# A change to a kernel

A Trainium2 kernel in raw Bass. Each change is traced through the code before it is run; then its result is given, and at the end why.

## The inputs

From the reference program:

~~~python
D_MODEL = 1024
BATCH = 1
SEQ = 256
DEPTH = 1
HEAD_DIM = 64
ROPE_THETA = 10000.0
NORM_EPS = 1e-6
NEG_INF = -1e30
NSA_HEADS = 8
NSA_KV_HEADS = 2
NSA_GROUP = NSA_HEADS // NSA_KV_HEADS
CMP_BLOCK = 32
CMP_STRIDE = 16
SLC_BLOCK = 64
SLC_TOPN = 16
WINDOW = 512
SLC_QBLOCK = 64
WIN_QBLOCK = 128
DSA_HEADS = 8
DSA_KV_RANK = 128
IDX_HEADS = 8
IDX_DIM = 64
DSA_TOPK = 256
DSA_QBLOCK = 128
PEER_HEADS = 8
PEER_KEYS = 128
PEER_EXPERTS = PEER_KEYS * PEER_KEYS
PEER_KEY_DIM = 128
PEER_HALF = PEER_KEY_DIM // 2
PEER_TOPK = 16
PEER_CHUNK = 128
NSA_Q_DIM = NSA_HEADS * HEAD_DIM
NSA_KV_DIM = NSA_KV_HEADS * HEAD_DIM
DSA_Q_DIM = DSA_HEADS * HEAD_DIM
IDX_Q_DIM = IDX_HEADS * IDX_DIM
IN_SPLITS = (NSA_Q_DIM, NSA_KV_DIM, NSA_KV_DIM, NSA_KV_DIM, NSA_KV_DIM, NSA_KV_DIM, NSA_KV_DIM,
             3 * NSA_HEADS, DSA_Q_DIM, DSA_KV_RANK, IDX_Q_DIM, IDX_DIM, IDX_HEADS, 2 * D_MODEL)
D_IN = sum(IN_SPLITS)
kernel_name = "hybrid_nsa_dsa_peer_adaln_block"
def setup_inputs(seed: int = 0) -> dict:
    key = jax.random.key(seed)
    ks = jax.random.split(key, 24)
    L, D = DEPTH, D_MODEL
    nrm = lambda k, shape, std: jax.random.normal(k, shape, jnp.float32) * std
    gain = lambda k, shape: 1.0 + 0.05 * jax.random.normal(k, shape, jnp.float32)
    return {
        "x": nrm(ks[0], (BATCH, SEQ, D), 1.0),
        "c": nrm(ks[1], (BATCH, D), 1.0),
        "ada_w": nrm(ks[2], (L, D, 6 * D), 0.5 * D ** -0.5),
        "ada_b": nrm(ks[3], (L, 6 * D), 0.01),
        "norm1_g": gain(ks[4], (L, D)),
        "w_in": nrm(ks[5], (L, D, D_IN), D ** -0.5),
        "cmp_pos": nrm(ks[6], (L, CMP_BLOCK, HEAD_DIM), 0.1),
        "cmp_w1_k": nrm(ks[7], (L, CMP_BLOCK, HEAD_DIM, HEAD_DIM), (CMP_BLOCK * HEAD_DIM) ** -0.5),
        "cmp_w2_k": nrm(ks[8], (L, HEAD_DIM, HEAD_DIM), HEAD_DIM ** -0.5),
        "cmp_w1_v": nrm(ks[9], (L, CMP_BLOCK, HEAD_DIM, HEAD_DIM), (CMP_BLOCK * HEAD_DIM) ** -0.5),
        "cmp_w2_v": nrm(ks[10], (L, HEAD_DIM, HEAD_DIM), HEAD_DIM ** -0.5),
        "kv_norm_g": gain(ks[11], (L, DSA_KV_RANK)),
        "w_uk": nrm(ks[12], (L, DSA_KV_RANK, HEAD_DIM), DSA_KV_RANK ** -0.5),
        "w_uv": nrm(ks[13], (L, DSA_KV_RANK, HEAD_DIM), DSA_KV_RANK ** -0.5),
        "w_br_nsa": nrm(ks[14], (L, NSA_Q_DIM, D), NSA_Q_DIM ** -0.5),
        "w_br_dsa": nrm(ks[15], (L, DSA_Q_DIM, D), DSA_Q_DIM ** -0.5),
        "w_out": nrm(ks[16], (L, D, D), D ** -0.5),
        "norm2_g": gain(ks[17], (L, D)),
        "peer_wq": nrm(ks[18], (L, D, PEER_HEADS * PEER_KEY_DIM), D ** -0.5),
        "peer_subkeys": nrm(ks[19], (L, PEER_HEADS, 2, PEER_KEYS, PEER_HALF), PEER_HALF ** -0.5),
        "peer_u": nrm(ks[20], (L, PEER_EXPERTS, D), D ** -0.5),
        "peer_v": nrm(ks[21], (L, PEER_EXPERTS, D), 0.5),
        "final_g": gain(ks[22], (D,)),
    }
def setup_inputs(seed=0):
    import zlib
    import numpy as np
    out = dict(_drawn_inputs(seed))
    spreads = {}
    factors = {'ada_b': 4.758,
     'norm1_g': 4.893,
     'cmp_pos': 7.117,
     'cmp_w1_k': 3.693,
     'cmp_w2_k': 3.697,
     'kv_norm_g': 8.0,
     'norm2_g': 3.009}
    for name, (base, spread) in spreads.items():
        noise = np.random.default_rng([zlib.crc32(name.encode()), seed]).standard_normal(out[name].shape)
        drawn = base * np.exp(spread * noise) if base else spread * noise
        out[name] = jnp.asarray(drawn.astype(out[name].dtype))
    for name, factor in factors.items():
        out[name] = (out[name] * factor).astype(out[name].dtype)
    return out
~~~

## The kernel

This version passes the check below. Parts that the changes do not touch are left out, as marked.

~~~python
from contextlib import ExitStack
import concourse.bass as bass
import numpy as np
from concourse import mybir
F32 = mybir.dt.float32
F32R = mybir.dt.float32r
I32 = mybir.dt.int32
U32 = mybir.dt.uint32
ALU = mybir.AluOpType
ACT = mybir.ActivationFunctionType
AX = mybir.AxisListType
P = 128
D = 1024
KT = D // P
T = 256
TT = T // P
DH = 64
HALF = DH // 2
HEADS = 8
# ... lines 20 to 23 left out
NCMP = T // CMP_STEP - 1
TOPK_DSA = min(256, T // 4)
KEYS = 128
# ... lines 27 to 46 left out
for _n, _w in (("c", KT), ("ada_b", 6 * KT), ("g1", KT), ("g2", KT), ("gf", KT), ("kvg", 1)):
    PAR[_n] = (_at, _at + _w)
    _at += _w
# ... lines 50 to 63 stand in the diff
WCOLS = KT * 512
QI, QD, QN = 0, 8, 16
# ... lines 66 to 71 left out
        c, tt = ROPES[r]
# ... lines 73 to 78 left out
    for tt in range(TT):
        jobs.append(("ckv", tt))
    for tt in range(TT):
# ... lines 82 to 86 left out
BRANCHES = (("slc", QN, KS, 1), ("win", QN, KW, 2), ("dsa", QD, KD, None))
UNITS = [(b, tt, hp) for tt in range(TT) for b in range(3) for hp in range(HEADS // 2)]
# ... lines 89 to 101 stand in the diff
OLD = [max((i for i in range(g) if SLOT[i] == SLOT[g]), default=None) for g in range(STEPS)]
SHARE = 6
ON_DVE = [v for v in range(FIRST_STEPS) if v % SHARE == SHARE // 2]
ON_PE = [v for v in range(STEPS) if v not in ON_DVE]
# ... lines 106 to 113 stand in the diff
    with ExitStack() as ctx:
        def sb(name, cols, parts=P, dt=F32):
# ... lines 116 to 124 left out
        mod = sb("mod", 6 * KT)
        scale1 = sb("scale1", KT)
        scale2 = sb("scale2", KT)
        silu = sb("silu", 3 * KT)
        ones = sb("ones", P)
# ... lines 130 to 138 left out
        def param(name):
            return par[:, PAR[name][0]:PAR[name][1]]
# ... lines 141 to 146 left out
        hT = tiles(arena[:, at:at + KT * T], KT)
# ... lines 148 to 151 left out
        q2T = tiles(arena[:, at + D:at + 2 * D], KT)
        sq2 = tiles(arena[:, at + 2 * D:at + 3 * D], KT)
        g2diag = arena[:, at:at + D]
        h2row = [extra[:, 11 * D:12 * D], arena[:, at + 3 * D:at + 4 * D]]
# ... lines 156 to 164 left out
        gates = [tiles(arena[:, at + tt * 16 * P:at + (tt + 1) * 16 * P], 16) for tt in range(TT)]
        sub = [arena[:, at + tt * 2048:at + (tt + 1) * 2048].rearrange("p (s n) -> p s n", n=KEYS) for tt in range(TT)]
# ... lines 167 to 173 left out
        rope_a = scr[:, 1088:1600]
        rope_b = scr[:, 1600:2112]
# ... lines 176 to 194 left out
        h2 = hT
# ... lines 196 to 201 left out
        skT = arena[:, 3 * WCOLS - D:3 * WCOLS]
# ... lines 203 to 221 left out
        weight = tk[:, at + STEPS:at + 2 * STEPS]
# ... lines 223 to 238 left out
        o_nsa = [ring[:, 3072 + i * 512:3072 + (i + 1) * 512] for i in range(2)]
        o_dsa = [rope_a, rope_b]
# ... lines 241 to 247 stand in the diff
        w1_in, w2_in, out_done = sem("w1_in"), sem("w2_in"), sem("out_done")
        w_in = [sem(f"w_in{s}") for s in range(WSLOTS)]
# ... lines 250 to 254 left out
        root_ready, h_ready, ada_done = sem("root_ready"), sem("h_ready"), sem("ada_done")
        ada_first, ada_summed, x_scaled = sem("ada_first"), sem("ada_summed"), sem("x_scaled")
        z_done, z_read, zv_ready, zk_ready = sem("z_done"), sem("z_read"), sem("zv_ready"), sem("zk_ready")
# ... lines 258 to 261 left out
        blk_ready, hid_done, hid_in, tanh_done = sem("blk_ready"), sem("hid_done"), sem("hid_in"), sem("tanh_done")
# ... lines 263 to 267 left out
        fill_done, fill_out = sem("fill_done"), sem("fill_out")
        o_ready, ot_done, ot_ready = sem("o_ready"), sem("ot_done"), sem("ot_ready")
        gates_ready, br_done, merged_ready = sem("gates_ready"), sem("br_done"), sem("merged_ready")
        mo_done, x1_ready, sq2_ready = sem("mo_done"), sem("x1_ready"), sem("sq2_ready")
        ssq2_ready, root2_ready, h2_ready = sem("ssq2_ready"), sem("root2_ready"), sem("h2_ready")
        h2_scaled = sem("h2_scaled")
        q2_done, q2_ready, sub_done, sub_ready = sem("q2_done"), sem("q2_ready"), sem("sub_done"), sem("sub_ready")
        top_ready, gate_exp, eid_ready = sem("top_ready"), sem("gate_exp"), sem("eid_ready")
        h2row_done, x1row_done, x1row_out = sem("h2row_done"), sem("x1row_done"), sem("x1row_out")
        h2row_out = sem("h2row_out")
        g2diag_ready, g2row_done, g2row_out = sem("g2diag_ready"), sem("g2row_done"), sem("g2row_out")
        g2_ready = sem("g2_ready")
# ... lines 280 to 282 left out
        def chunk(eng, kind, m):
            n = CHUNK_NO[kind, m]
            eng.wait_ge(w_in[SLOT_OF[n]], 16 * (USE_OF[n] + 1))
            return wslot[SLOT_OF[n]]
        def piece(eng, kind, m, j=0):
            n = LATE_NO[kind, m, j]
            eng.wait_ge(late_in[n % LSLOTS], 16 * (n // LSLOTS + 1))
# ... lines 290 to 297 stand in the diff
        def _(sp):
            sp.dma_start(par[:, :], A["par"]).then_inc(par_in, 16)
            sp.dma_start(x3, A["x"].rearrange("(k p) t -> p k t", p=P)).then_inc(x_in, 16)
            for n, (kind, m) in enumerate(LOADS):
                if BEFORE[n] is not None:
                    old, i = LOADS[BEFORE[n]]
                    sp.wait_ge(*{"ada": (ada_summed, i + 1), "win": (z_done, 2 * i + 2), "gate": (fill_done, 4 * i + 4)}[old])
# ... lines 305 to 310 left out
                sp.dma_start(dst, src).then_inc(w_in[SLOT_OF[n]], 16)
# ... lines 312 to 326 stand in the diff
            for n in range(TT + 1):
                sp.wait_ge(y_ready, n + 1)
                tt, half = (0, slice(0, D)) if n == 0 else (1, slice((n - 1) * 512, n * 512))
                sp.dma_start(out[tt * P:(tt + 1) * P, half], x2[tt][:, half]).then_inc(out_done, 16)
            sp.wait_ge(out_done, 16 * (TT + 1))
        @block.tensor
        def _(pe):
            def ada(m):
                pe.wait_ge(ada_summed, m + 1)
                if m < 4:
                    for c in range(4):
                        for i in range(2):
                            last = nc.tensor.matmul(B[7][:, 4 * m + c:4 * m + c + 1], ada_part[m % 2][i][:, c * P:(c + 1) * P],
                                                    ones[:, 0:1], start=(i == 0), stop=(i == 1))
# ... lines 341 to 347 stand in the diff
                for k in range(KT):
                    pe.wait_ge(ready, k + 1)
                    last = nc.tensor.matmul(B[bank][:, 0:T], ones[:, :], src[:, k, :], start=(k == 0), stop=(k == KT - 1))
# ... lines 351 to 355 left out
            def project(c, pos):
                w = chunk(pe, "win", c)[:, 0:KT * CHUNK_COLS[c]].rearrange("p (k n) -> p k n", k=KT)
                for tt in range(TT):
                    n = 2 * pos + tt
                    if pos in (2, 3):
                        pe.wait_ge(z_read, n - 3)
# ... lines 362 to 369 left out
            def job(n):
# ... lines 371 to 387 left out
                else:
                    tt, = what
# ... lines 390 to 395 stand in the diff
            for n in range(0, 4):
# ... lines 397 to 404 left out
            pe.wait_ge(w2_in, 48)
# ... lines 406 to 411 stand in the diff
                for l in range(CMP_LEN // 2):
                    last = nc.tensor.matmul(B[7][0:DH, 320 + 64 * v:320 + 64 * v + 2 * NCMP], w1[:, l, :], blk[:, v, l, :],
                                            start=(l == 0), stop=(l == CMP_LEN // 2 - 1))
            last.then_inc(hid_done, 1)
            for n in range(first_qn, len(JOBS)):
                job(n)
            for q in range(8):
                tt, hp = divmod(q, 4)
                ns = (tt + 1) * P
# ... lines 421 to 441 stand in the diff
            gate(1)
            pe.wait_ge(cmpkv_ready, 2)
            pe.wait_ge(relu_done, 8)
            for tt in range(TT):
                for h in range(HEADS):
# ... lines 447 to 450 left out
            for tt in range(TT):
                pe.wait_ge(pc_ready, tt + 1)
                nc.tensor.transpose(B[2 + tt][0:HEADS * NCMP, 0:P], pc[:, tt, :], ident).then_inc(pct_done, 1)
# ... lines 454 to 513 left out
            def branch(tt, m):
# ... lines 515 to 525 left out
                last.then_inc(br_done, 1)
            def mix_out(tt, m):
# ... lines 528 to 531 left out
                for k in range(KT):
# ... lines 533 to 543 stand in the diff
                    pe.wait_ge(q2_ready, KT * tt + m - 1)
                for k in range(KT):
                    if m == 0:
                        pe.wait_ge(h2_ready, KT * tt + k + 1)
# ... lines 548 to 563 stand in the diff
                return last
# ... lines 565 to 572 left out
                last.then_inc(v_used, 1)
# ... lines 574 to 598 stand in the diff
                if g - 1 in PE_NO:
                    value_step(g - 1)
                if g - BEHIND - 2 in UNIT_AT:
                    unit_transposes(UNIT_AT[g - BEHIND - 2])
                if g - 2 * BEHIND - 2 in UNIT_AT:
                    unit_output(UNIT_AT[g - 2 * BEHIND - 2])
                if g == AT_OT:
                    turn_outputs(1)
                if AT_BR <= g < AT_BR + 2 * KT and (g - AT_BR) % 2 == 0:
                    branch(1, (g - AT_BR) // 2)
# ... lines 609 to 630 stand in the diff
                    for half in range(2):
                        last = nc.tensor.matmul(B[half][:, :], ones[:, :], g2diag[:, half * 512:(half + 1) * 512],
# ... lines 633 to 635 left out
        def _(pool):
            for g in range(STEPS):
                if g in (0, 4):
# ... lines 639 to 648 stand in the diff
                elif old is not None:
                    pool.wait_ge(v_added, DVE_NO[old] + 1)
# ... lines 651 to 653 left out
        def _(act):
            steps = [0]
            def link(ins):
                steps[0] += 1
                ins.then_inc(act_step, 1)
                act.wait_ge(act_step, steps[0])
# ... lines 660 to 664 left out
            nc.scalar.activation(silu[:, KT:2 * KT], param("c"), ACT.Exp, scale=-1.0).then_inc(cexp, 1)
# ... lines 666 to 668 left out
            def ada_start(m):
                w = chunk(act, "ada", m).rearrange("p (k n) -> p k n", k=KT)
                if m >= 2:
                    act.wait_ge(ada_done, m - 1)
# ... lines 673 to 678 left out
            nc.scalar.activation(rstd[:, :], B[0][:, 0:T], ACT.Sqrt, bias=eps[:, 0:1], scale=1.0 / D).then_inc(root_ready, 1)
            for m in range(1, 4):
                ada_start(m)
            for k in range(KT):
                act.wait_ge(x_scaled, k + 1)
                nc.scalar.activation(hT[:, k, :], hT[:, k, :], ACT.Identity, bias=mod[:, k:k + 1]).then_inc(h_ready, 1)
# ... lines 685 to 703 left out
            for tt in range(TT):
                act.wait_ge(z_done, 4 + tt + 1)
                nc.scalar.activation(zv[:, tt, :], B[tt][:, :], ACT.Copy).then_inc(zv_ready, 1)
# ... lines 707 to 712 left out
            for n in range(8, len(JOBS)):
# ... lines 714 to 734 stand in the diff
                nc.scalar.activation(pc[:, tt, :], pc[:, tt, :], ACT.Exp, scale=DH ** -0.5).then_inc(cexp_done, 1)
            gate_copy(2)
            for tt in range(TT):
                act.wait_ge(pct_done, tt + 1)
                nc.scalar.activation(pcT[tt][0:HEADS * NCMP, :], B[2 + tt][0:HEADS * NCMP, 0:P], ACT.Copy).then_inc(pct_ready, 1)
# ... lines 740 to 748 left out
            def unit_pt(u):
# ... lines 750 to 753 left out
                nc.scalar.activation(pT[u % 2][:, 0:n], B[2 + u % 2][:, 0:n], ACT.Copy).then_inc(pt_ready, 1)
            def turn_copies(tt):
                for b in range(2):
                    act.wait_ge(ot_done, 2 * tt + b + 1)
                    nc.scalar.activation(oT[:, b, :, :], B[b][:, :].rearrange("p (k t) -> p k t", k=4), ACT.Copy).then_inc(ot_ready, 1)
# ... lines 759 to 762 left out
            def square2(tt, k):
                act.wait_ge(x1_ready, KT * tt + k + 1)
                nc.scalar.activation(sq2[:, k, :], x3[:, k, tt * P:(tt + 1) * P], ACT.Square).then_inc(sq2_ready, 1)
            def root2(tt):
                act.wait_ge(ssq2_ready, tt + 1)
                nc.scalar.activation(rstd[:, tt * P:(tt + 1) * P], B[2][:, 0:P], ACT.Sqrt, bias=eps[:, 0:1],
                                     scale=1.0 / D).then_inc(root2_ready, 1)
            def shift2(tt, k):
                h = h2[:, k, tt * P:(tt + 1) * P]
                act.wait_ge(h2_scaled, KT * tt + k + 1)
                nc.scalar.activation(h, h, ACT.Identity, bias=mod[:, 3 * KT + k:3 * KT + k + 1]).then_inc(h2_ready, 1)
# ... lines 774 to 789 stand in the diff
                if u >= 1:
                    unit_pt(u - 1)
                if u < EACH:
                    gate_copy(UNIT_GATE[u])
            act.wait_ge(fill_out, 16)
# ... lines 795 to 799 left out
                square2(0, k)
# ... lines 801 to 814 stand in the diff
                if v % BLOCK == 0:
                    act.wait_ge(w_ready, v // BLOCK + 1)
                if v in DVE_NO:
                    nc.scalar.activation(amount[:, v:v + 1], gel[:, v:v + 1], ACT.Copy, scale=weight[:, v:v + 1]).then_inc(amount_ready, 1)
                    return
                link(nc.scalar.activation(amount[:, v:v + 1], gel[:, v:v + 1], ACT.Copy, scale=weight[:, v:v + 1]))
# ... lines 821 to 823 left out
                nc.scalar.activation(diag[i % DIAGS], ident, ACT.Identity, scale=amount[:, v:v + 1]).then_inc(diag_ready, 1)
# ... lines 825 to 831 stand in the diff
                if g - BEHIND in UNIT_AT:
                    unit_exp(UNIT_AT[g - BEHIND])
                if g - 2 * BEHIND - 2 in UNIT_AT:
                    unit_pt(UNIT_AT[g - 2 * BEHIND - 2])
# ... lines 836 to 839 left out
                if AT_OUT <= g - BEHIND < AT_OUT + 2 * KT and (g - BEHIND - AT_OUT) % 2 == 0:
                    square2(1, (g - BEHIND - AT_OUT) // 2)
                if g == AT_SSQ + BEHIND:
                    root2(1)
                if g == AT_SSQ + BEHIND + 2:
                    for k in range(KT):
# ... lines 846 to 853 stand in the diff
                    for tt in range(TT):
                        act.wait_ge(x1row_done, tt + 1)
                        nc.scalar.activation(x1row[tt], BB[tt][:, :], ACT.Copy).then_inc(x1row_out, 1)
                if g == AT_G2ROW - 1:
                    act.wait_ge(g2_ready, 1)
                    for k in range(KT):
                        nc.scalar.activation(g2diag[:, k * P:(k + 1) * P], ident, ACT.Identity,
                                             scale=mod[:, 5 * KT + k:5 * KT + k + 1]).then_inc(g2diag_ready, 1)
                if g == AT_G2ROW + 1:
                    act.wait_ge(g2row_done, 1)
                    nc.scalar.activation(g2row, BB[0][:, :], ACT.Copy).then_inc(g2row_out, 1)
# ... lines 865 to 874 left out
        def _(dve):
            steps = [0]
            V = nc.vector
            def link(ins):
                steps[0] += 1
                ins.then_inc(dve_step, 1)
                dve.wait_ge(dve_step, steps[0])
            V.memset(eps[:, :], EPS)
            V.memset(ones[:, :], 1.0).then_inc(const_set, 1)
            dve.wait_ge(cexp, 1)
            link(V.tensor_scalar(silu[:, KT:2 * KT], silu[:, KT:2 * KT], 1.0, None, ALU.add))
            link(V.reciprocal(silu[:, 2 * KT:3 * KT], silu[:, KT:2 * KT]))
# ... lines 887 to 899 stand in the diff
                    dve.wait_ge(dve_step, summed[m, k - 2])
                if k < 2:
                    ins = V.tensor_scalar(acc, w, silu[:, k:k + 1], None, ALU.mult)
                else:
                    ins = V.scalar_tensor_tensor(acc, w, silu[:, k:k + 1], acc, ALU.mult, ALU.add)
                ins.then_inc(dve_step, 1)
                steps[0] += 1
                summed[m, k] = steps[0]
                if k == KT - 1:
                    dve.wait_ge(dve_step, steps[0])
                    V.tensor_tensor(ada_buffer(m, 0), ada_buffer(m, 0), acc, ALU.add).then_inc(ada_summed, 1)
            def ada_rest(m):
# ... lines 912 to 923 left out
                ins.then_inc(ada_summed, 1)
# ... lines 925 to 930 left out
            dve.wait_ge(ada_done, 4)
            link(V.tensor_tensor(mod[:, 0:2 * KT], B[7][:, 0:2 * KT], param("ada_b")[:, 0:2 * KT], ALU.add))
            link(V.tensor_scalar(scale1[:, :], mod[:, KT:2 * KT], 1.0, None, ALU.add))
            link(V.tensor_tensor(scale1[:, :], scale1[:, :], param("g1"), ALU.mult))
            for k in range(KT):
                V.scalar_tensor_tensor(hT[:, k, :], x3[:, k, :], scale1[:, k:k + 1], rstd[:, :], ALU.mult, ALU.mult).then_inc(x_scaled, 1)
            def rope(r):
# ... lines 938 to 960 left out
                else:
                    last.then_inc(z_read, 1)
                    read[0] += 1
                    dve.wait_ge(z_read, read[0])
                if r >= 2:
                    dve.wait_ge(job_done, 1 + max(j for j, w in enumerate(JOBS) if w[0] == "rope" and w[1] == r - 2))
                V.tensor_tensor(rq[r % 2][:, 0:cols], rope_a[:, 0:cols], rope_b[:, 0:cols], ALU.add).then_inc(roped, 1)
# ... lines 968 to 1040 left out
            rows = HEADS * NCMP
# ... lines 1042 to 1044 left out
            for tt in range(TT):
                dve.wait_ge(cs_done, tt + 1)
                s = pc[:, tt, :].rearrange("p (h n) -> p h n", h=HEADS)
                add = table("cmp_add").rearrange("p (a n) -> p a n", a=TT)[:, tt, :].unsqueeze(1).to_broadcast([P, HEADS, NCMP])
# ... lines 1049 to 1066 left out
            def finish(g):
# ... lines 1068 to 1073 left out
                if b == 2:
                    V.tensor_tensor(o_dsa[tt].rearrange("p (h f) -> p h f", h=HEADS), o,
                                    r.unsqueeze(2).to_broadcast([P, HEADS, DH]), ALU.mult).then_inc(o_read, 1)
                    dve.wait_ge(o_read, g + 1)
                else:
                    link(V.tensor_tensor(r, r, gate3[:, tt, :, BRANCHES[b][3]], ALU.mult))
                    V.tensor_tensor(otmp.rearrange("p (h f) -> p h f", h=HEADS), o,
                                    r.unsqueeze(2).to_broadcast([P, HEADS, DH]), ALU.mult).then_inc(o_read, 1)
# ... lines 1082 to 1110 left out
            def merge(tt, i):
                dve.wait_ge(br_done, KT * tt + 2 * i + 2)
# ... lines 1113 to 1116 left out
                V.tensor_tensor(hT[:, 2 * i:2 * i + 2, tt * P:(tt + 1) * P], both[:, :, 0, :], both[:, :, 1, :],
                                ALU.add).then_inc(merged_ready, 1)
                dve.wait_ge(merged_ready, 4 * tt + i + 1)
            def residual(tt, m):
                dve.wait_ge(mo_done, KT * tt + m + 1)
                x = x3[:, m, tt * P:(tt + 1) * P]
                V.scalar_tensor_tensor(x, B[m % 2][:, 0:P], mod[:, 2 * KT + m:2 * KT + m + 1], x, ALU.mult, ALU.add).then_inc(x1_ready, 1)
# ... lines 1124 to 1130 left out
            for u in range(EACH):
# ... lines 1132 to 1134 left out
                for m, k in UNIT_ADA[u]:
                    ada_step(m, k)
                if u >= 6 and (u - 6) % 4 == 0:
# ... lines 1138 to 1147 stand in the diff
                select(1, 2 * i + 1)
                merge(0, i)
# ... lines 1150 to 1164 left out
            def next8of(values, indices, works):
# ... lines 1166 to 1168 left out
                    dve.wait_ge(dve_step, done[i])
                    last = mark(V.max_index(indices[i][:, 8:16], values[i][:, 8:16], works[i]))
# ... lines 1171 to 1177 stand in the diff
                next8of([vals[:, i, :] for i in range(2)], [idx[:, i, :] for i in range(2)], iwork)
                V.tensor_copy(idxf[:, 1, :], idx[:, 1, :])
                link(V.tensor_scalar(idxf[:, 0, :], idx[:, 0, :], float(KEYS), None, ALU.mult))
# ... lines 1181 to 1189 left out
            def pairs_best(b):
                best8of([cand[:, 0, :]], [top], [place], [cwork])
                next8of([top], [place], [cwork])
                V.tensor_tensor(weight[:, b * BLOCK:(b + 1) * BLOCK], top, top[:, 0:1].to_broadcast([P, TOPK]),
                                ALU.subtract).then_inc(top_ready, 1)
# ... lines 1195 to 1204 left out
            def expert_sums(b, lo, hi):
# ... lines 1206 to 1208 left out
                V.tensor_copy(expert[:, b * BLOCK + lo:b * BLOCK + hi], eid[:, lo:hi]).then_inc(eid_ready, 1)
                dve.wait_ge(eid_ready, b + 2 if b else 1 + lo // 4)
            def normalize(b):
                w = weight[:, b * BLOCK:(b + 1) * BLOCK]
                dve.wait_ge(gate_exp, b + 1)
# ... lines 1214 to 1216 left out
            def dot(g):
                if g % FIRST_HALF == 0:
                    dve.wait_ge(h2row_out, g // FIRST_HALF + 1)
                dve.wait_ge(uv_in[SLOT[g]], 16 * (USE[g] + 1))
                row = uv_slot[SLOT[g]][:, 0:D]
                V.tensor_tensor_reduce(out=row, in0=row, in1=h2row[g // FIRST_HALF], scale=1.0, scalar=0.0,
                                       op0=ALU.mult, op1=ALU.add, accum_out=dots[:, g:g + 1]).then_inc(u_used, 1)
# ... lines 1224 to 1229 left out
            def value_sum(v):
# ... lines 1231 to 1235 left out
                else:
                    dve.wait_ge(v_added, i)
                    V.scalar_tensor_tensor(e_sum, row, amount[:, v:v + 1], e_sum, ALU.mult, ALU.add).then_inc(v_added, 1)
# ... lines 1239 to 1247 left out
            for g in range(STEPS):
# ... lines 1249 to 1271 left out
                if g - 3 * BEHIND - 2 in UNIT_AT and UNIT_AT[g - 3 * BEHIND - 2] % 4 == 3:
                    finish(UNIT_AT[g - 3 * BEHIND - 2] // 4)
                    if UNIT_AT[g - 3 * BEHIND - 2] == len(UNITS) - 1:
                        heads_done(1)
                if AT_BR <= g - 2 - BEHIND < AT_BR + 2 * KT and (g - 2 - BEHIND - AT_BR) % 4 == 0:
                    merge(1, (g - 2 - BEHIND - AT_BR) // 4)
                if AT_OUT <= g - BEHIND < AT_OUT + 2 * KT and (g - BEHIND - AT_OUT) % 2 == 0:
# ... lines 1279 to 1291 stand in the diff
                    dve.wait_ge(g2row_out, 1)
                    dve.wait_ge(x1row_out, TT)
                    link(V.tensor_tensor(x2[0], acc[0][:, :], e_sum, ALU.add))
                    link(V.tensor_tensor(x2[0], x2[0], g2row, ALU.mult))
                    V.tensor_tensor(x2[0], x2[0], x1row[0], ALU.add).then_inc(x2_ready, 1)
# ... lines 1297 to 1300 left out
            for lo, hi in ((0, 512), (512, D)):
                link(V.tensor_tensor(x2[1][:, lo:hi], acc[1][:, lo:hi], g2row[:, lo:hi], ALU.mult))
                V.tensor_tensor(x2[1][:, lo:hi], x2[1][:, lo:hi], x1row[1][:, lo:hi], ALU.add).then_inc(x2_ready, 1)
            dve.wait_ge(sq3_ready, 3)
            V.tensor_tensor(ssum[:, 3:4], ssum[:, 1:2], ssum[:, 2:3], ALU.add).then_inc(sq3_ready, 1)
# ... lines 1306 to 1330 left out
    source = {"br": lambda m, j: tiles(w_br[j], slice(0, D // 2), slice(256 * m, 256 * (m + 1))),
              "out": lambda m, j: tiles(w_out, every, slice(P * m, P * (m + 1))),
              "wq": lambda m, j: tiles(peer_wq, every, slice(P * m, P * (m + 1))),
              "ada": lambda m, j: tiles(ada_w, slice(256 * j, 256 * (j + 1)), slice(512 * m, 512 * (m + 1)))}
# ... lines 1335 to 1378 left out
~~~

## The check

Each version is built for the chip and then run in the instruction-level simulator with its race detector on. The run must end, and the outputs must be finite and agree with the reference within bounds. A version can fail by a data race, a semaphore race, a deadlock, NaN or inf, wrong values, a read of memory that it has not written, or a refusal by the build. The simulator fills memory that was never written with NaN and refuses most reads of bytes that still belong to an earlier tile. The race detector takes semaphore waits and drains, with what follows from them, as order. Queue order serves between TensorE's matmuls and transposes, except in the row-tile case below; on another engine it does not order a compute instruction's write after an earlier compute instruction's read, whatever the distance. It also counts as data races, when nothing orders them, two engines on one PSUM bank and 32-partition quadrant, reads included; two matmuls from different row tiles of one tiling mode into one bank and quadrant; and two Pool instructions in which different Q7 cores both read or both write the same 16 partitions, the cores being counted from each operand's start partition. A wait on an engine's compute instruction covers its earlier compute instructions. Most reads of SBUF or PSUM bytes last written under another tensor's name are refused, padding included.

## Change 1, to the kernel above

~~~diff
--- before.py
+++ after.py
@@ -50,14 +50,14 @@
 PAR_W = _at
 LOADS = [("ada", m) for m in range(4)] + [("win", m) for m in range(len(CHUNKS))]
 LOADS += [("gate", 0), ("ada", 4), ("gate", 1), ("ada", 5), ("ada", 6), ("gate", 2), ("ada", 7), ("ada", 8),
-          ("gate", 3), ("ada", 9)]
+          ("gate", 3), ("ada", 9), ("ada", 10), ("ada", 11)]
 LOADS += [(kind, m) for kind in ("br", "out", "wq") for m in range(2)]
 WSLOTS = 6
 LATE = [("br", q, b) for q in range(4) for b in range(2)] + [("out", m, 0) for m in range(KT)] + [("wq", m, 0) for m in range(KT)]
-LATE += [("ada", m, j) for m in (10, 11) for j in range(4)]
 LATE_NO = {c: n for n, c in enumerate(LATE)}
 LSLOTS = 4
-SLOT_OF = [n % WSLOTS for n in range(len(LOADS))]
+POST_SLOT = {("br", 0): 3, ("br", 1): 4, ("out", 0): 5, ("out", 1): 2, ("wq", 0): 1, ("wq", 1): 0}
+SLOT_OF = [POST_SLOT[c] if c in POST_SLOT else n % WSLOTS for n, c in enumerate(LOADS)]
 USE_OF = [SLOT_OF[:n].count(SLOT_OF[n]) for n in range(len(LOADS))]
 BEFORE = [max((i for i in range(n) if SLOT_OF[i] == SLOT_OF[n]), default=None) for n in range(len(LOADS))]
 CHUNK_NO = {c: n for n, c in enumerate(LOADS)}
@@ -89,13 +89,15 @@
 GROUPS = len(UNITS) // 4
 EACH = len(UNITS) // TT
 UNIT_GATE = [4 + u if u < EACH else None for u in range(len(UNITS))]
-UNIT_ADA = [[(4 + u // 2, 4 * (u % 2) + k) for k in range(4)] if u < EACH else [] for u in range(len(UNITS))]
+ADA_STEPS = [(m, k) for m in range(4, 12) for k in range(KT)]
+UNIT_ADA = [ADA_STEPS[u * 64 // EACH:(u + 1) * 64 // EACH] if u < EACH else [] for u in range(len(UNITS))]
+ADA_AT = {u + 2: m for u in range(EACH) for m, k in UNIT_ADA[u] if k == KT - 1}
 BLOCK = TOPK
 BLOCKS = TT * HEADS
 STEPS = BLOCKS * BLOCK
 FIRST_STEPS = STEPS // TT
 DIAGS = 8
-MORE, MOST = 56, 146
+MORE, MOST = 56, 119
 SLOT = [g % 7 if g < MORE else (7, 8, 0, 1, 2, 3, 4, 5, 6)[(g - MORE) % 9] if g < MOST else
         (9, 10, 7, 8, 0, 1, 2, 3, 4, 5, 6)[(g - MOST) % 11] for g in range(STEPS)]
 USE = [SLOT[:g].count(SLOT[g]) for g in range(STEPS)]
@@ -106,8 +108,8 @@
 PE_NO = {v: i for i, v in enumerate(ON_PE)}
 DVE_NO = {v: i for i, v in enumerate(ON_DVE)}
 UNIT_AT = {2 + 3 * i: EACH + i for i in range(EACH)}
-AT_OT, AT_BR, AT_OUT, AT_SSQ, AT_WQ, AT_SUB, AT_H2ROW = 47, 51, 69, 88, 94, 112, 113
-AT_X1ROW, AT_ADA, AT_G2ROW, AT_OUT0 = 117, 116, 138, 143
+AT_OT, AT_BR, AT_OUT, AT_SSQ, AT_WQ, AT_H2ROW = 47, 51, 69, 88, 94, 113
+AT_X1ROW, AT_G2ROW, AT_OUT0 = 117, 128, 143
 BEHIND = 3
 FIRST_HALF = STEPS // TT
 def build(nc, A, out):
@@ -241,7 +243,7 @@
         BB = [ctx.enter_context(nc.psum_tensor(f"banks{i}", [P, 1024], F32)) for i in range(4)]
         B = [BB[i // 2][:, (i % 2) * 512:(i % 2 + 1) * 512] for i in range(8)]
         acc = [BB[3], BB[2]]
-        score_bank = [[B[4], B[5], B[6], B[7]], [B[0], B[1], B[2], B[3]]]
+        score_bank = [[BB[2], BB[3]], [BB[1], BB[2]]]
         merge_bank = [[B[4], B[5]], [B[2], B[3]]]
         o_bank = [B[4], B[5], B[4], B[5], B[4], B[5]]
         par_in, x_in, tab_in, sk_in = sem("par_in"), sem("x_in"), sem("tab_in"), sem("sk_in")
@@ -290,8 +292,6 @@
             return late[n % LSLOTS]
         ada_part = [ada_sum[0:4], [ring[:, 2048 + i * 512:2048 + (i + 1) * 512] for i in range(4)]]
         def ada_buffer(m, parity):
-            if m >= 10:
-                return (rope_a, rope_b)[parity]
             return ada_sum[5] if parity else (ada_sum[4], rq[1])[m % 2]
         block = ctx.enter_context(nc.Block())
         @block.sync
@@ -312,15 +312,14 @@
                 if n == CHUNK_NO["win", 1]:
                     sp.dma_start(w1k, A["cmp_w1_k"]).then_inc(w1_in, 16)
                     sp.dma_start(w1v, A["cmp_w1_v"]).then_inc(w1_in, 16)
-            sp.wait_ge(br_done, KT)
+            sp.wait_ge(mo_done, KT)
             sp.dma_start(skT, A["subkeys"]).then_inc(sk_in, 16)
             sp.wait_ge(q2_done, KT)
             sp.wait_ge(u_used, 24)
             for n in range(len(LATE)):
                 if n >= LSLOTS:
                     old, m, j = LATE[n - LSLOTS]
-                    sp.wait_ge(*{"br": (br_done, KT + 2 * m + 2), "out": (mo_done, KT + m + 1), "wq": (q2_done, KT + m + 1),
-                                 "ada": (ada_summed, m + 1)}[old])
+                    sp.wait_ge(*{"br": (br_done, KT + 2 * m + 2), "out": (mo_done, KT + m + 1), "wq": (q2_done, KT + m + 1)}[old])
                 sp.dma_start(late[n % LSLOTS], A["w_late"][n]).then_inc(late_in[n % LSLOTS], 16)
             sp.wait_ge(ot_ready, 2 * TT)
             sp.dma_start(gfrow, A["gf"]).then_inc(gf_in, 16)
@@ -341,7 +340,7 @@
                     last.then_inc(ada_done, 1)
                     return
                 for c in range(4):
-                    last = nc.tensor.matmul(B[7 if m < 10 else 3][:, 4 * m + c:4 * m + c + 1], ada_buffer(m, 0)[:, c * P:(c + 1) * P],
+                    last = nc.tensor.matmul(B[7][:, 4 * m + c:4 * m + c + 1], ada_buffer(m, 0)[:, c * P:(c + 1) * P],
                                             ones[:, 0:1], start=True, stop=True)
                 last.then_inc(ada_done, 1)
             def square_sum(bank, src, ready, done):
@@ -390,6 +389,14 @@
                     pe.wait_ge(job_out, n - 1)
                     last = nc.tensor.matmul(bank[:, 0:2 * DH], ckvT[:, tt * P:(tt + 1) * P], wukv, start=True, stop=True)
                 last.then_inc(job_done, 1)
+            def gate(m):
+                w = chunk(pe, "gate", m // 4).rearrange("p (k n) -> p k n", k=KT)
+                if m:
+                    pe.wait_ge(fill_out, m)
+                for k in range(KT):
+                    last = nc.tensor.matmul(B[6 if m else 3][:, 0:T], w[:, k, (m % 4) * P:(m % 4 + 1) * P], hT[:, k, :],
+                                            start=(k == 0), stop=(k == KT - 1))
+                last.then_inc(fill_done, 1)
             pe.wait_ge(tab_in, 16)
             project(0, 0)
             project(1, 1)
@@ -406,6 +413,8 @@
             first_qn = min(j for j, w in enumerate(JOBS) if w[0] == "rope" and w[1] == 8)
             for n in range(10, first_qn):
                 job(n)
+            pe.wait_ge(z_read, 6)
+            gate(0)
             pe.wait_ge(w1_in, 32)
             pe.wait_ge(blk_ready, 1)
             for v, w1 in enumerate((w1k, w1v)):
@@ -421,21 +430,14 @@
                 if q == 0:
                     pe.wait_ge(job_out, len(JOBS))
                     pe.wait_ge(z_read, 10 - 2)
+                if q == 3:
+                    pe.wait_ge(fill_out, 1)
                 if q >= 4:
                     pe.wait_ge(relu_done, q - 3)
                 for i in range(2):
                     last = nc.tensor.matmul(B[q % 4][:, i * ns:(i + 1) * ns], q_tile[tt][:, QI + 2 * hp + i, :],
                                             kT[:, KI, 0:ns], start=True, stop=True)
                 last.then_inc(logit_done, 1)
-            def gate(m):
-                w = chunk(pe, "gate", m // 4).rearrange("p (k n) -> p k n", k=KT)
-                if m:
-                    pe.wait_ge(fill_out, m)
-                for k in range(KT):
-                    last = nc.tensor.matmul(B[6][:, 0:T], w[:, k, (m % 4) * P:(m % 4 + 1) * P], hT[:, k, :],
-                                            start=(k == 0), stop=(k == KT - 1))
-                last.then_inc(fill_done, 1)
-            gate(0)
             pe.wait_ge(hid_ready, 1)
             nc.tensor.matmul(B[7][0:DH, P:P + 2 * NCMP], w2kv[:, 0:DH], hid[:, 300:330], start=True, stop=True)
             nc.tensor.matmul(B[7][0:HEADS * NCMP, T:T + DH], hidrep, w2kv[:, DH:2 * DH], start=True, stop=True).then_inc(cmpkv_done, 1)
@@ -533,11 +535,11 @@
                     last = nc.tensor.matmul(B[m % 2][:, 0:P], w[:, k, :], hT[:, k, tt * P:(tt + 1) * P],
                                             start=(k == 0), stop=(k == KT - 1))
                 last.then_inc(mo_done, 1)
-            def square_sum2(tt):
-                for k in range(KT):
-                    pe.wait_ge(sq2_ready, KT * tt + k + 1)
-                    last = nc.tensor.matmul(B[2][:, 0:P], ones[:, :], sq2[:, k, :], start=(k == 0), stop=(k == KT - 1))
-                last.then_inc(ssq2_ready, 1)
+            def square_sum2(tt, k):
+                pe.wait_ge(sq2_ready, KT * tt + k + 1)
+                last = nc.tensor.matmul(B[2][:, 0:P], ones[:, :], sq2[:, k, :], start=(k == 0), stop=(k == KT - 1))
+                if k == KT - 1:
+                    last.then_inc(ssq2_ready, 1)
             def query(tt, m):
                 w = columns("wq", tt, m)
                 if m >= 2:
@@ -548,16 +550,14 @@
                     last = nc.tensor.matmul(B[m % 2][:, 0:P], w[:, k, :], h2[:, k, tt * P:(tt + 1) * P],
                                             start=(k == 0), stop=(k == KT - 1))
                 last.then_inc(q2_done, 1)
-            def key_scores(tt):
-                pe.wait_ge(q2_ready, KT * (tt + 1))
+            def head_scores(tt, h):
+                pe.wait_ge(q2_ready, KT * tt + h + 1)
                 pe.wait_ge(sk_in, 16)
-                for n in range(4):
-                    hq, c = divmod(n, 2)
-                    for i in range(4):
-                        h = 4 * hq + i
-                        last = nc.tensor.matmul(score_bank[tt][n][:, i * KEYS:(i + 1) * KEYS], q2T[c * DH:(c + 1) * DH, h, :],
-                                                skT[c * DH:(c + 1) * DH, h * KEYS:(h + 1) * KEYS], start=True, stop=True)
-                    last.then_inc(sub_done, 1)
+                for c in range(2):
+                    last = nc.tensor.matmul(score_bank[tt][h // 4][:, c * 512 + (h % 4) * KEYS:c * 512 + (h % 4 + 1) * KEYS],
+                                            q2T[c * DH:(c + 1) * DH, h, :], skT[c * DH:(c + 1) * DH, h * KEYS:(h + 1) * KEYS],
+                                            start=True, stop=True)
+                last.then_inc(sub_done, 1)
             def rows(dst, src, tt):
                 for k in range(KT):
                     last = nc.tensor.transpose(dst[:, k * P:(k + 1) * P], src[:, k, tt * P:(tt + 1) * P], ident)
@@ -574,25 +574,31 @@
             for u in range(EACH + 2):
                 if u < EACH:
                     unit_scores(u)
-                    if u >= 3 and u % 2:
-                        ada(4 + (u - 3) // 2)
+                if u in ADA_AT:
+                    ada(ADA_AT[u])
+                if u < EACH:
                     gate(UNIT_GATE[u])
                 if 0 <= u - 1 < EACH:
                     unit_transposes(u - 1)
                 if u >= 2:
                     unit_output(u - 2)
-            ada(9)
             turn_outputs(0)
             for m in range(KT):
                 branch(0, m)
             for m in range(KT):
                 mix_out(0, m)
-            square_sum2(0)
-            for m in range(KT):
-                query(0, m)
-            key_scores(0)
-            rows(BB[1], h2, 0).then_inc(h2row_done, 1)
-            pe.wait_ge(sub_ready, 4)
+                if m >= 3:
+                    square_sum2(0, m - 3)
+            for k in range(KT - 3, KT):
+                square_sum2(0, k)
+            for m in range(KT + 1):
+                if m < KT:
+                    query(0, m)
+                if m:
+                    head_scores(0, m - 1)
+                if m == 3:
+                    rows(BB[1], h2, 0).then_inc(h2row_done, 1)
+            pe.wait_ge(sub_ready, HEADS)
             for g in range(STEPS + 1):
                 if g in UNIT_AT:
                     unit_scores(UNIT_AT[g])
@@ -609,22 +615,20 @@
                 if AT_OUT <= g < AT_OUT + 2 * KT and (g - AT_OUT) % 2 == 0:
                     mix_out(1, (g - AT_OUT) // 2)
                 if g == AT_SSQ:
-                    square_sum2(1)
+                    for k in range(KT):
+                        square_sum2(1, k)
                 if AT_WQ <= g < AT_WQ + 2 * KT and (g - AT_WQ) % 2 == 0:
                     query(1, (g - AT_WQ) // 2)
-                if g == AT_SUB:
-                    key_scores(1)
+                if AT_WQ <= g - BEHIND - 1 < AT_WQ + 2 * KT and (g - BEHIND - 1 - AT_WQ) % 2 == 0:
+                    head_scores(1, (g - BEHIND - 1 - AT_WQ) // 2)
                 if g == AT_H2ROW:
-                    rows(BB[2], h2, 1).then_inc(h2row_done, 1)
+                    pe.wait_ge(q2_ready, TT * KT)
+                    rows(BB[0], h2, 1).then_inc(h2row_done, 1)
                 if g == AT_X1ROW:
-                    pe.wait_ge(sub_ready, 8)
+                    pe.wait_ge(h2row_out, TT)
+                    pe.wait_ge(sub_ready, TT * HEADS)
                     for tt in range(TT):
                         rows(BB[tt], x3, tt).then_inc(x1row_done, 1)
-                if g == AT_ADA + KT + 1:
-                    pe.wait_ge(x1row_out, TT)
-                    ada(10)
-                if g == AT_G2ROW - 3:
-                    ada(11)
                 if g == AT_G2ROW:
                     pe.wait_ge(g2diag_ready, KT)
                     pe.wait_ge(x1row_out, 1)
@@ -639,10 +643,12 @@
                     pool.wait_ge(eid_ready, 1 + g // 4)
                 elif g % BLOCK == 0:
                     pool.wait_ge(eid_ready, g // BLOCK + 2)
+                if g == 5:
+                    pool.wait_ge(q2_done, 4)
                 if g == MORE:
                     pool.wait_ge(ot_done, 2 * TT)
                 if g == MOST:
-                    pool.wait_ge(ada_summed, 12)
+                    pool.wait_ge(q2_done, TT * KT)
                 old = OLD[g]
                 if old in PE_NO:
                     pool.wait_ge(v_used, PE_NO[old] + 1)
@@ -714,21 +720,21 @@
                 job_copy(n)
             act.wait_ge(zk_ready, 2)
             nc.scalar.activation(ssig.rearrange("p (a n) -> p a n", a=TT), zk[:, :, 0:24], ACT.Exp, scale=-1.0).then_inc(gexp, 1)
+            def gate_copy(m):
+                act.wait_ge(fill_done, m + 1)
+                for tt in range(TT):
+                    last = nc.scalar.activation(gates[tt][:, m, :], B[6 if m else 3][:, tt * P:(tt + 1) * P], ACT.Copy)
+                last.then_inc(fill_out, 1)
+            act.wait_ge(hid_done, 1)
+            gate_copy(0)
             for q in range(8):
                 ns = (q // 4 + 1) * P
                 act.wait_ge(logit_done, q + 1)
                 if q >= 2:
                     act.wait_ge(relu_used, q - 1)
                 nc.scalar.activation(relu[q % 2][:, 0:2 * ns], B[q % 4][:, 0:2 * ns], ACT.Relu, scale=DH ** -0.5).then_inc(relu_done, 1)
-            def gate_copy(m):
-                act.wait_ge(fill_done, m + 1)
-                for tt in range(TT):
-                    last = nc.scalar.activation(gates[tt][:, m, :], B[6][:, tt * P:(tt + 1) * P], ACT.Copy)
-                last.then_inc(fill_out, 1)
             act.wait_ge(hid_in, 1)
             nc.scalar.activation(hid[:, 120:180], hid[:, 120:180], ACT.Tanh, scale=float(np.sqrt(2.0 / np.pi))).then_inc(tanh_done, 1)
-            act.wait_ge(hid_done, 1)
-            gate_copy(0)
             gate_copy(1)
             for tt in range(TT):
                 act.wait_ge(cs_in, tt + 1)
@@ -774,16 +780,18 @@
             def query_copy(tt, m):
                 act.wait_ge(q2_done, KT * tt + m + 1)
                 nc.scalar.activation(q2T[:, m, :], B[m % 2][:, 0:P], ACT.Copy).then_inc(q2_ready, 1)
-            def key_copies(tt):
-                for n in range(4):
-                    hq, c = divmod(n, 2)
-                    act.wait_ge(sub_done, 4 * tt + n + 1)
-                    nc.scalar.activation(sub[tt].rearrange("p (h c) n -> p h c n", c=2)[:, 4 * hq:4 * hq + 4, c, :],
-                                         score_bank[tt][n][:, :].rearrange("p (s n) -> p s n", s=4),
-                                         ACT.Copy).then_inc(sub_ready, 1)
+            def head_copy(tt, h):
+                act.wait_ge(sub_done, HEADS * tt + h + 1)
+                nc.scalar.activation(sub[tt][:, 2 * h:2 * h + 2, :],
+                                     score_bank[tt][h // 4][:, :].rearrange("p (c i n) -> p c i n", c=2, i=4)[:, :, h % 4, :],
+                                     ACT.Copy).then_inc(sub_ready, 1)
             def h2row_copy(tt):
                 act.wait_ge(h2row_done, tt + 1)
-                nc.scalar.activation(h2row[tt], BB[1 + tt][:, :], ACT.Copy).then_inc(h2row_out, 1)
+                nc.scalar.activation(h2row[tt], BB[1 - tt][:, :], ACT.Copy).then_inc(h2row_out, 1)
+            def gate_exponent(b):
+                act.wait_ge(top_ready, b + 1)
+                w = weight[:, b * BLOCK:(b + 1) * BLOCK]
+                nc.scalar.activation(w, w, ACT.Exp).then_inc(gate_exp, 1)
             for u in range(EACH + 1):
                 if u < EACH:
                     unit_exp(u)
@@ -801,14 +809,15 @@
             root2(0)
             for k in range(KT):
                 shift2(0, k)
-            for m in range(KT):
-                query_copy(0, m)
-            key_copies(0)
-            h2row_copy(0)
-            def gate_exponent(b):
-                act.wait_ge(top_ready, b + 1)
-                w = weight[:, b * BLOCK:(b + 1) * BLOCK]
-                nc.scalar.activation(w, w, ACT.Exp).then_inc(gate_exp, 1)
+            for m in range(KT + 1):
+                if m < KT:
+                    query_copy(0, m)
+                if m:
+                    head_copy(0, m - 1)
+                if m == 3:
+                    h2row_copy(0)
+                if m == 5:
+                    gate_exponent(0)
             def diagonal(v):
                 act.wait_ge(u_used, v + 1)
                 link(nc.scalar.activation(gel[:, v:v + 1], dots[:, v:v + 1], ACT.Gelu))
@@ -825,7 +834,6 @@
             def out_square(n, tt, lo, hi):
                 act.wait_ge(x2_ready, n + 1)
                 nc.scalar.activation(square[:, lo:hi], x2[tt][:, lo:hi], ACT.Square, accum_out=ssum[:, n:n + 1]).then_inc(sq3_ready, 1)
-            gate_exponent(0)
             for g in range(STEPS):
                 b, i = divmod(g, BLOCK)
                 diagonal(g)
@@ -846,8 +854,8 @@
                         shift2(1, k)
                 if AT_WQ <= g - BEHIND < AT_WQ + 2 * KT and (g - BEHIND - AT_WQ) % 2 == 0:
                     query_copy(1, (g - BEHIND - AT_WQ) // 2)
-                if g == AT_SUB + BEHIND:
-                    key_copies(1)
+                if AT_WQ <= g - 2 * BEHIND - 1 < AT_WQ + 2 * KT and (g - 2 * BEHIND - 1 - AT_WQ) % 2 == 0:
+                    head_copy(1, (g - 2 * BEHIND - 1 - AT_WQ) // 2)
                 if g == AT_H2ROW + BEHIND:
                     h2row_copy(1)
                 if g == AT_X1ROW + BEHIND:
@@ -887,13 +895,10 @@
             V.tensor_tensor(silu[:, 0:KT], silu[:, 2 * KT:3 * KT], param("c"), ALU.mult).then_inc(silu_ready, 1)
             summed = {}
             def ada_step(m, k):
-                if m >= 10:
-                    w = piece(dve, "ada", m, k // 2)[:, (k % 2) * 512:(k % 2 + 1) * 512]
-                else:
-                    w = chunk(dve, "ada", m).rearrange("p (k n) -> p k n", k=KT)[:, k, :]
+                w = chunk(dve, "ada", m).rearrange("p (k n) -> p k n", k=KT)[:, k, :]
                 acc = ada_buffer(m, k % 2)
                 if m >= 6 and k == 0:
-                    dve.wait_ge(ada_done, m if m == 11 else m - 1)
+                    dve.wait_ge(ada_done, m - 1)
                 if m >= 5 and k == 1:
                     dve.wait_ge(ada_summed, m)
                 if k >= 2:
@@ -1138,10 +1143,11 @@
                     finish((u - 6) // 4)
             finish(2)
             heads_done(0)
-            dve.wait_ge(ada_done, 10)
-            link(V.tensor_tensor(mod[:, 2 * KT:5 * KT], B[7][:, 2 * KT:5 * KT], param("ada_b")[:, 2 * KT:5 * KT], ALU.add))
+            dve.wait_ge(ada_done, 12)
+            link(V.tensor_tensor(mod[:, 2 * KT:6 * KT], B[7][:, 2 * KT:6 * KT], param("ada_b")[:, 2 * KT:6 * KT], ALU.add))
             link(V.tensor_scalar(scale2[:, :], mod[:, 4 * KT:5 * KT], 1.0, None, ALU.add))
-            link(V.tensor_tensor(scale2[:, :], scale2[:, :], param("g2"), ALU.mult))
+            V.tensor_tensor(scale2[:, :], scale2[:, :], param("g2"), ALU.mult).then_inc(g2_ready, 1)
+            dve.wait_ge(g2_ready, 1)
             dve.wait_ge(fill_done, 16)
             for i in range(4):
                 select(1, 2 * i)
@@ -1171,7 +1177,7 @@
                 dve.wait_ge(dve_step, last)
             def halves_first(b):
                 tt, h = divmod(b, HEADS)
-                dve.wait_ge(sub_ready, 4 * tt + 2 * (h // 4) + 2)
+                dve.wait_ge(sub_ready, HEADS * tt + h + 1)
                 best8of([sub[tt][:, 2 * h + i, :] for i in range(2)], [vals[:, i, :] for i in range(2)],
                         [idx[:, i, :] for i in range(2)], iwork)
             def halves_second(b):
@@ -1279,13 +1285,6 @@
                     residual(1, (g - BEHIND - AT_OUT) // 2)
                 if g == AT_SSQ + BEHIND + 2:
                     norm2(1)
-                if AT_ADA <= g < AT_ADA + KT:
-                    ada_step(10, g - AT_ADA)
-                if AT_ADA + KT + 3 <= g < AT_ADA + 2 * KT + 3:
-                    ada_step(11, g - AT_ADA - KT - 3)
-                if g == AT_G2ROW - 2:
-                    dve.wait_ge(ada_done, 12)
-                    V.tensor_tensor(mod[:, 5 * KT:6 * KT], B[3][:, 5 * KT:6 * KT], param("ada_b")[:, 5 * KT:6 * KT], ALU.add).then_inc(g2_ready, 1)
                 if g == AT_OUT0:
                     dve.wait_ge(v_used, FIRST_HALF - len(ON_DVE))
                     dve.wait_ge(v_added, len(ON_DVE))
~~~

### Trace

1. The hunks, in order.
 - LOADS: `ada` 10 and 11 join, LATE loses them, and `POST_SLOT` remaps the six post loads.
 - UNIT_ADA spreads 64 ada steps over the units, with `ADA_AT` for PE. MOST goes from 146 to 119, AT_G2ROW moves from 138 to 128, and AT_SUB and AT_ADA go.
 - `score_bank` becomes pairs of two-bank tensors: `[[BB[2], BB[3]], [BB[1], BB[2]]]`.
 - `ada_buffer` loses its m >= 10 case.
 - SP: skT waits `mo_done` instead of `br_done`; the late waits lose ada.
 - PE: ada writes B[7] for every m. `gate(0)` moves ahead into B[3], with `z_read` 6 before it and `fill_out` 1 at q == 3.
 - PE: `square_sum2` is per k. `key_scores` becomes `head_scores` per head, interleaved with `query`. `rows(…, 1)` goes to BB[0], and ada(10), ada(11) leave the main loop.
 - Pool: `q2_done` 4 at g == 5, and `q2_done` 16 at MOST.
 - ACT: `gate_copy(0)` moves earlier; `key_copies` becomes `head_copy`; `gate_exponent(0)` moves into the query loop.
 - DVE: one mod add for 2*KT to 6*KT, `g2_ready` from scale2, and `sub_ready` counted per head.

2. Load slots. Five win chunks fit the ten z outputs, which puts gate0 at n=9, ada10 at 19, ada11 at 20 and br0 at 21. CHUNKS itself is left out. Under that count br0 in slot 3 follows ada7 (`ada_summed` 8), br1 follows ada8, and out0 in slot 5 follows gate3 (`fill_done` 16). out1 in slot 2 follows ada11 (12), wq0 follows ada10 and wq1 follows ada9. All of these kinds are in the wait dictionary. skT is columns 3*WCOLS-D to 3*WCOLS; if the wslots are laid end to end, that is the tail of slot 2. out1 is then there, and `sp.wait_ge(mo_done, KT)` covers mix_out's reads. The placement of wslots and uv_slot is left out, so whether g = 0 to 4 of Pool avoids wq0 cannot be settled.

3. Do the ada steps deadlock? EACH is 12. UNIT_ADA[0] is steps 0 to 4, u=5 is 26 to 31, and u=11 is 58 to 63. The k == 7 steps are 7, 15, 23, 31, 39, 47, 55 and 63. They fall in u = 1, 2, 4, 5, 7, 8, 10 and 11, so ADA_AT is {3:4, 4:5, 6:6, 7:7, 9:8, 10:9, 12:10, 13:11}, with no key lost and 13 inside range(14).
 DVE's wait `dve.wait_ge(ada_done, m - 1)` comes at m=6, u=3 for ada(4) on PE at u=3; at m=8, u=6 for ada(6) at u=6; and at m=11, u=10 for ada(9) at u=10. Each PE ada follows only `unit_scores(u)` and earlier trips. ada11's load waits `fill_done` 12, which is gate(11) at u=7. No cycle appears in the printed lines.

4. The mod add reads B[7] columns 16 to 47 after `dve.wait_ge(ada_done, 12)`. PE's next printed use of B[7] is head_scores for h >= 4, which needs h2 from DVE's later norm work. The `g2_ready` increment is on scale2's last write, and DVE waits on it before using scale2; ACT's wait at AT_G2ROW - 1 also covers the mod add before it. This closes.

5. gate(0) in B[3]: the earlier occupants of B[3] are projections, whose readers `z_read` counts. Six reads, less the two zv copies that ACT makes, reach n=7. ACT copies gate 0 and increments `fill_out`. PE waits for it at q == 3 before logits reach B[3]. ACT's copy comes before the relu loop, so PE's wait does not depend on later ACT work. gate(1) still waits `fill_out` 1. This closes as far as printed.

6. Head scores, first trips of tt=0. PE runs, for m = 0 to 8, `query(0, m)` and then `head_scores(0, m - 1)`. The new lines are `pe.wait_ge(q2_ready, KT * tt + h + 1)` and a matmul into `score_bank[tt][h // 4][:, c * 512 + (h % 4) * KEYS:…]`. For tt=0, heads 0 to 3 all write BB[2]: c=0 goes to bank B[4] and c=1 to bank B[5], at columns 0, 128, 256 and 384. Each output covers all 128 partitions.
 ACT runs `query_copy(0, m)` and then `head_copy(0, m - 1)`. head_copy(0, h) waits `sub_done` h+1 and reads both banks of the same BB[2] at that head's columns.
 Can PE write head 1 while ACT reads head 0? PE's sequence is query(0), query(1), head_scores(0), query(2), head_scores(1). Its waits after head_scores(0) are `q2_ready` 1 for query(2) and `q2_ready` 2 for head_scores(1). The second `q2_ready` increment comes from query_copy(0, 1). ACT's sequence is query_copy(0), query_copy(1), head_copy(0), query_copy(2), head_copy(1). So the increment that lets head_scores(0, 1) go stands before head_copy(0, 0) on ACT, and does not cover it.

7. Could another wait order head_copy(0, 0) before head_scores(0, 1)? `sub_ready` would, but PE's only wait on it for tt=0 is `pe.wait_ge(sub_ready, HEADS)` after the loop. `sk_in` is a load. `query` is printed around its waits: `q2_ready` at m-1 and, for m == 0, `h2_ready`. The weight wait in `columns` concerns wq loads, which SP issues before these copies. The reverse order fails too: head_copy(0, 0) waits `sub_done` 1, which says nothing of head 1's matmuls. The pair is unordered, on one bank and the same four quadrants.

8. Do disjoint columns excuse it? The Trainium skill's PSUM page says TensorE writing while ScalarE reads one bank and quadrant collides even at disjoint columns, and asks for guarding by bank and quadrant. The check counts it likewise. The removed form gave each n its own bank, four matmuls and one copy, so no bank was written after its copy could start.
 Middle trip: head_scores(0, 3) waits `q2_ready` 4, from query_copy(3), and head_copy(2) follows that on ACT; both use BB[2]. Last pair: head_scores(0, 7) waits 8, from query_copy(7), and head_copy(6) follows; both use BB[3].

9. tt=1: head_scores(1, i) is at PE g = 98 + 2i, and head_copy(1, i) is at ACT g = 101 + 2i. head_scores(1, i + 1) is at PE g = 100 + 2i, with only `q2_ready` 8 + i + 2 from query_copy(1, i + 1) at ACT g = 99 + 2i. That again precedes the head copy, so the same pair stands open in BB[1].

10. Remaining places. `sub[tt]` is written one head at a time and DVE waits `HEADS * tt + h + 1`, so that read is ordered. `gate_exponent(0)` at m == 5 needs `top_ready` from block 0, which needs only head 0's copy; no cycle. At MOST, `q2_done` 16 follows the last late wq use, since LATE now ends with wq.

11. Ranking: the unordered PSUM bank pair, PE's head h+1 write against ACT's head h read, follows from printed waits alone and does not depend on timing. The undecided Pool overlay would be of the same class. No earlier build refusal or deadlock was found. The forecast is a data race first at head_scores(0, 1) against head_copy(0, 0) on B[4] and B[5].

Verdict before the run: it fails with a data race (chance of passing: 6 in 100).

### Result

The version failed with a data race.

~~~text
PsumBankConflict: PSUM bank conflict (core 0): PE WRITE(banks2) and the earlier Activation READ(banks2) both use PSUM bank 4, partitions 0-31, and nothing orders them: the earlier instruction is Activation instruction #171 and engine PE is only synchronized with Activation instructions through #170.
Prior Instruction I-3739 : ACT Activation wait:S[sub_done]>=1 out=[dt.float32@arena_set+23040:[[32768, 128], [1, 256]]] in=[dt.float32@banks2_set:[[1024, 128], [512, 2], [1, 128]], 0, 1, 0] func=ActivationFunctionType.Copy  update:S[sub_ready]++1
Current Instruction I-1080 :  PE Matmult wait:S[sk_in]>=16 out=[dt.float32@banks2_set+128:[[1024, 128], [1, 128]]] in=[dt.float32@arena_set+11392:[[32768, 64], [1, 128]], dt.float32@arena_set+15488:[[32768, 64], [1, 128]]] start_tensor_calc=True stop_tensor_calc=True tile_size=(64, 128) tile_position=(0, 0) 
~~~

## Trying a fix

Steps 6 to 8 found this pair. Activation #171 (I-3739), `sub_done` >= 1, is head_copy(0, 0) on banks2; PE's I-1080 at +128 is head_scores(0, 1), synchronized only through #170. A repair must count `sub_ready`; putting it in `head_scores` also mends step 9's pair.

~~~diff
--- before.py
+++ after.py
@@ -553,4 +553,6 @@
             def head_scores(tt, h):
                 pe.wait_ge(q2_ready, KT * tt + h + 1)
+                if h % 4:
+                    pe.wait_ge(sub_ready, HEADS * tt + h)
                 pe.wait_ge(sk_in, 16)
                 for c in range(2):
~~~

Each later head of a bank pair now starts after the preceding head's copy. The risk is a deadlock: for tt=1, PE at g = 98 + 2i waits for ACT at g = 99 + 2i, whose diagonal likely needs only value steps about eight or nine back, already issued. For tt=0 the copy precedes `gate_exponent(0)`. The remaining doubt is a hidden overlay race on left-out slots, such as step 2's wq0 region; it weighs more than the deadlock. Chance of passing: 77 in 100.

The patched version passed the check.

The pass confirms the wait as a cure. The patched version was not run on a chip. It gives up overlap between a head's matmuls and the preceding head's copy within a bank pair; heads 0 and 4 skip the wait. "For tt=0 the copy precedes `gate_exponent(0)`" holds for heads 0 to 4 only: `head_copy(0, 5)` and later ones follow it, yet its `top_ready` needs only head 0's copy. The diagonal's dependence was a guess at left-out lines. "A repair must count `sub_ready`" is too strict: with `head_copy(0, m - 1)` ahead of `query_copy(0, m)` on ACT, PE's `q2_ready` wait would cover that copy for tt=0 too (not run).

## Why change 1 failed

A wait must cover the ACT read of the same bank and quadrant, whatever the columns. Before the change, each of the four score groups had its own bank, with one copy after the group. The Trainium skill's PSUM page reports errors and wrong reads for TensorE writes against ScalarE reads there, disjoint columns included, so a chip whose accesses overlap is harmed (not run).

The trace in hindsight. The forecast was right, and steps 6 to 8 decided it. Recounted: the `ADA_AT` table, the slots under five win chunks, the `ada_done` waits, and the tt=1 trips at 98 + 2i, 101 + 2i and 99 + 2i. Step 9 is inexact for the later heads: at i = 3 the two heads use different bank pairs and do not meet, and heads 4 to 7 stand open in BB[2], not BB[1]. Step 2 rested on left-out `CHUNKS` and slot placement; step 5 partly on left-out projections. The patched version leaves those lines alone, so its pass closes the doubt over Pool's early slots and wq0 for the simulator only.

To carry over. When one large PSUM evacuation becomes per-head copies interleaved with matmuls, check that each write's wait covers the previous copy from the same bank and quadrant, since disjoint columns do not separate two engines.
